# A change to a kernel

A Trainium2 kernel in raw Bass. Each change is traced through the code before it is run; then its result is given, and at the end why.

## The inputs

From the reference program:

~~~python
D_MODEL = 1024
BATCH = 1
SEQ = 512
DEPTH = 1
MEM_LEN = 256
POOL_WINDOWS = (2, 4, 8, 16)
POOL_GROUPS = 4
POOL_GROUP_DIM = D_MODEL // 8
POOL_DIM = POOL_GROUPS * POOL_GROUP_DIM
MLA_HEADS = 8
QK_NOPE_DIM = 128
QK_ROPE_DIM = 64
V_HEAD_DIM = 128
Q_LORA_RANK = 384
KV_LORA_RANK = 256
MLA_V_DIM = MLA_HEADS * V_HEAD_DIM
ROPE_THETA = 10000.0
Q_BLOCK = 128
XATTN_HEADS = 4
XATTN_HEAD_DIM = 128
XATTN_DIM = XATTN_HEADS * XATTN_HEAD_DIM
N_BRANCHES = 3
IN_SPLIT_SIZES = (POOL_DIM, Q_LORA_RANK, KV_LORA_RANK, QK_ROPE_DIM, XATTN_DIM, N_BRANCHES * D_MODEL)
D_IN = sum(IN_SPLIT_SIZES)
N_GROUPS = 4
EXPERTS_PER_GROUP = 8
N_EXPERTS = N_GROUPS * EXPERTS_PER_GROUP
TOP_K = 2
D_EXPERT = D_MODEL // 4
MOE_BLOCK = 128
RMS_EPS = 1e-6
NEG_INF = -1e30
DEPTH_2 = 2
HEAD_DIM = 64
A_Q_HEADS = 8
A_KV_HEADS = 2
WINDOW = 128
B_HEADS = 8
WIN_ROWS = 8
WIN_COLS = 16
QCOLS = 16
KCOLS = QCOLS + WIN_COLS
C_Q_HEADS = 8
C_KV_HEADS = 2
A_Q = A_Q_HEADS * HEAD_DIM
BRANCH_WIDTH = A_Q
def setup_inputs(seed=0):
    out = dict(first_inputs(seed))
    for name, value in second_inputs(seed + 1).items():
        if name != "x":
            out[name + "_2"] = value
    return out
def setup_inputs(seed=0):
    import zlib
    import numpy as np
    out = dict(_drawn_inputs(seed))
    spreads = {}
    factors = {'gate_b': 3.481,
     'q_norm_g': 3.494,
     'mem_norm_g': 3.924,
     'b_router_group': 5.914,
     'b_router_expert': 4.364,
     'ffn1_norm_2': 4.73,
     'mix_norm_2': 8.0,
     'sink_a_2': 8.0,
     'rpb_b_2': 6.037,
     'qnorm_c_2': 8.0,
     'knorm_c_2': 8.0,
     'ffn2_norm_2': 4.974,
     'final_norm_2': 2.728}
    for name, (base, spread) in spreads.items():
        noise = np.random.default_rng([zlib.crc32(name.encode()), seed]).standard_normal(out[name].shape)
        drawn = base * np.exp(spread * noise) if base else spread * noise
        out[name] = __import__('jax').numpy.asarray(drawn.astype(out[name].dtype))
    for name, factor in factors.items():
        out[name] = (out[name] * factor).astype(out[name].dtype)
    return out
~~~

## The kernel

This version passes the check below. Parts that the changes do not touch are left out, as marked.

~~~python
import math
from contextlib import ExitStack, contextmanager
import numpy as np
import concourse.bass as bass
from concourse import mybir
F32 = mybir.dt.float32
F32R = mybir.dt.float32r
I32 = mybir.dt.int32
ALU = mybir.AluOpType
ACT = mybir.ActivationFunctionType
AX = mybir.AxisListType
P = 128
D = 1024
DC = D // P
SEQ = 512
META = 16
L = SEQ + META
MEM = 256
HALF = L // 2
BANK = 512
N_ACC = 4
EPS = 1e-6
# ... lines 23 to 30 left out
EXPERTS = 32
# ... lines 32 to 51 left out
G1 = {}
# ... lines 53 to 55 left out
    G1[_name] = _at
# ... lines 57 to 75 left out
    def next(self, name, k=1):
        self.n[name] = self.n.get(name, 0) + k
        return self.now(name)
# ... lines 79 to 83 left out
    def acc(self, b=None):
        if b is None:
            b, self.turn = self.turn, (self.turn + 1) % N_ACC
        return b, self.next(("acc", b))
    @contextmanager
    def loop(self, eng, times, first=0, **per):
        per = {(("acc", int(k[3:])) if k.startswith("acc") else k): v for k, v in per.items()}
        assert per["panel"] % 2 == 0, "a loop's body takes panels from both slots alike"
        before = dict(self.n)
# ... lines 93 to 128 left out
    def __init__(self, M, scores, lo, hi, turns, values, scale, mode="plain", table=None, head=None,
                 opens=False, closes=False, to=None, sink=None):
        self.M, self.scores, self.lo, self.hi, self.turns, self.values = M, scores, lo, hi, turns, values
        self.scale, self.mode, self.table, self.head = scale, mode, table, head
# ... lines 133 to 139 left out
        self.wide, self.slots, self.stride, self.tiles, self.scale = wide, slots, stride, tiles, scale
# ... lines 141 to 150 left out
def build(nc, mem, x, meta, positions, tables, g1, g2, tab, w8, w11, wexp, y, rows_in, rows_out):
    ctx = ExitStack()
    def sb(name, shape, dt=F32):
        return ctx.enter_context(nc.sbuf_tensor(name, shape, dt))
    def sem(name):
        return ctx.enter_context(nc.semaphore(name))
    with ctx:
        X = sb("X", [P, DC, L])
# ... lines 159 to 162 left out
        merged = sb("merged", [P, DC, L])
# ... lines 164 to 166 left out
        qb = sb("qb", [P, 4, L])
        kb = sb("kb", [P, 2, L])
# ... lines 169 to 173 left out
        t32 = sb("t32", [P, 3, L])
# ... lines 175 to 178 left out
        p1 = sb("p1", [P, N_G1])
        p2 = sb("p2", [P, N_G2])
        weigh = sb("weigh", [P, 2 * 2 + 2 * 2 + 3 * 2])
        sinks = sb("sinks", [P, 8 + 2 + 1])
        stat = sb("stat", [P, 2, AHEAD + 1])
        to_row = sb("to_row", [P, 2 * 4 + OVERFLOW], I32)
        share = sb("share", [P, 2 * 4])
        ps = ctx.enter_context(nc.psum_tensor("ps", [P, 2 * N_ACC, BANK], F32))
        def table(name):
            return const[:, COLUMNS[name][0]:COLUMNS[name][0] + COLUMNS[name][1]]
        ident, ones, pairs = table("ident"), table("ones"), table("pairs")
# ... lines 190 to 205 left out
        acc_full = [sem(f"acc_full{i}") for i in range(N_ACC)]
        acc_free = [sem(f"acc_free{i}") for i in range(N_ACC)]
        src_ready = sem("src_ready")
        squares = sem("squares")
        sums_ready = sem("sums_ready")
        normed_chunk = sem("normed_chunk")
# ... lines 212 to 262 left out
        summed = sem("summed")
        y_ready = sem("y_ready")
        y_out = sem("y_out")
        def acc(b, n):
            return ps[:, 2 * b:2 * b + 2, 0:HALF] if n == L else ps[:, 2 * b, 0:n]
        def as_acc(ap, n):
            return ap.rearrange("p (a c) -> p a c", a=2) if n == L else ap
# ... lines 270 to 336 left out
        inverse = kb[:, 1, :]
# ... lines 338 to 340 left out
        def mla_steps():
            steps = []
            for half in range(2):
                for i in range(4):
                    n = P * (i + 1)
                    tok = slice(P * i, n)
                    steps.append(Step(
                        P, [(qb[:, half, tok], kb[:, half, 0:n], 0), (qb[:, 2 + half, tok], kr[:, 0:n], 0)], 0, n,
# ... lines 349 to 352 left out
        def mem_steps():
            steps = []
            for hd in range(2):
                for i in range(4):
                    steps.append(Step(
                        P, [(qb[:, hd, P * i:P * (i + 1)], kb[:, hd, 0:MEM], 0)], 0, MEM, [0, P],
# ... lines 359 to 366 left out
        e_raw = [stretch(merged, E_COLS * i) for i in range(4)] + [stretch(aux, 0), p_all[:, 0:E_COLS]]
        e_w_hi = [stretch(hid_hi, E_COLS * i) for i in range(E_PANELS)]
        e_w_lo = [stretch(hid_lo, E_COLS * i) for i in range(E_PANELS)]
        x_rows = [stretch(qb, 0), stretch(qb, E_COLS)]
        y_rows = [stretch(kb, 0), stretch(vb, 0)]
# ... lines 372 to 374 left out
            return tile[:, 0:DC, P * (n % 2):P * (n % 2 + 1)]
        def a_part(tile, n):
            return tile[:, 0:2, P * (2 + n % 2):P * (3 + n % 2)]
        def e_act(n):
            return t32[:, n % 2, 0:2 * P]
        def lo_part(n, p):
# ... lines 381 to 386 stand in the diff
        @block.tensor
        def _(pe):
            T = Tally()
            def halves(n):
                return [(0, 0, HALF), (1, HALF, HALF)] if n == L else [(0, 0, n)]
            def panel():
# ... lines 393 to 395 left out
            def take(b=None):
                b, k = T.acc(b)
                pe.wait_ge(acc_free[b], k)
                return b
# ... lines 400 to 403 left out
            def product(b, n, weights, acts, ready=None):
                last = len(weights) - 1
                for k, ((wh, wl), (ah, al)) in enumerate(zip(weights, acts)):
                    if ready is not None:
                        pe.wait_ge(ready[0], ready[1] + k + 1)
                    for i, (u, v) in enumerate(((wh, ah), (wh, al), (wl, ah))):
                        for bank, at, m in halves(n):
                            ins = pe.matmul(ps[:, 2 * b + bank, 0:m], u, v[:, at:at + m],
                                            start=(k == 0 and i == 0), stop=(k == last and i == 2))
                ins.then_inc(acc_full[b], 1)
            def turn_values(vT, tiles):
                pe.wait_ge(raw_q, T.next("raw"))
                b = take()
                for t, (at, _) in enumerate(tiles):
                    ins = pe.transpose(ps[:, 2 * b + t // 4, P * (t % 4):P * (t % 4 + 1)], vT[:, at:at + P], ident)
                ins.then_inc(acc_full[b], 1)
# ... lines 420 to 423 left out
            def norm_sum(n, src=None):
                pe.wait_ge(sums_ready, T.next("sums"))
                b = take()
                src = merged[:, 0, :] if src is None else src
                for bank, at, m in halves(n):
                    ins = pe.matmul(ps[:, 2 * b + bank, 0:m], ones, src[:, at:at + m], start=True, stop=True)
                ins.then_inc(acc_full[b], 1)
            def small(lhs, rhs, n):
                pe.wait_ge(raw_q, T.next("raw"))
                b = take()
                for bank, at, m in halves(n):
                    ins = pe.matmul(ps[:, 2 * b + bank, 0:m], lhs, rhs[:, at:at + m], start=True, stop=True)
                ins.then_inc(acc_full[b], 1)
# ... lines 437 to 439 left out
            def attention(steps):
                pe.wait_ge(q_ready, T.next("q"))
                def scores(t):
# ... lines 443 to 450 left out
                    ins.then_inc(acc_full[b], 1)
                def turn(t):
# ... lines 453 to 458 left out
                    ins.then_inc(acc_full[ACC_T], 1)
                def sum_values(t):
                    s = steps[t]
                    pe.wait_ge(acc_free[ACC_T], turned[t] + 1)
# ... lines 463 to 469 left out
                    if s.closes:
                        ins.then_inc(acc_full[ACC_O], 1)
# ... lines 472 to 482 left out
            def paired_attention(pairs, shape, begun=None):
                scored, turned, exped = T.now("p_max"), T.now("p_turned"), T.now("p_exp")
                copied, inverted = T.now("p_copied"), T.now("p_inverse")
                for b in (0, 1, ACC_T):
                    pe.wait_ge(acc_free[b], T.now(("acc", b)) + 1)
# ... lines 488 to 512 left out
                def values(t):
# ... lines 514 to 527 left out
                    if s.closes:
                        ins.then_inc(acc_full[ACC_O], 1)
# ... lines 530 to 571 left out
            def normed():
# ... lines 573 to 641 left out
            ins.then_inc(acc_full[b], 1)
            pe.wait_ge(ident_ready, 1)
            for t in range(4):
# ... lines 645 to 649 left out
                ins.then_inc(acc_full[t], 1)
# ... lines 651 to 660 left out
            ins.then_inc(acc_full[b], 1)
# ... lines 662 to 668 left out
            def gate_up(n):
# ... lines 670 to 673 left out
                for p in range(4):
                    pe.wait_ge(*lo_part(n, p))
                    for k in (2 * p, 2 * p + 1):
                        cols = slice(BANK * (k % 2), BANK * (k % 2 + 1))
                        wh, wl = e_w_hi[p][:, cols], e_w_lo[p][:, cols]
                        for i, (u, v) in enumerate(((xh, wh), (xl, wh), (xh, wl))):
                            ins = pe.matmul(ps[:, 2, :], u[:, k, :], v, start=k == 0 and i == 0, stop=k == DC - 1 and i == 2)
                    ins.then_inc(up_used if p < 3 else up_full, 1)
            def turn_a(n):
# ... lines 683 to 685 left out
                for f in range(2):
                    ins = pe.transpose(ps[:, 6, P * f:P * (f + 1)], e_act(n)[:, P * f:P * (f + 1)], ident)
                ins.then_inc(a_turned, 1)
            def down_rows(n):
# ... lines 690 to 693 left out
                for f in range(2):
                    pe.wait_ge(*lo_part(n, 4 + f))
                    wh, wl = e_w_hi[4 + f], e_w_lo[4 + f]
                    for i, (u, v) in enumerate(((ah, wh), (al, wh), (ah, wl))):
                        for half in range(2):
                            ins = pe.matmul(ps[:, 4 + half, :], u[:, f, :], v[:, BANK * half:BANK * (half + 1)],
                                            start=f == 0 and i == 0, stop=f == 1 and i == 2)
                    ins.then_inc(y_full if f else down_used, 1)
            for b in range(N_ACC):
                pe.wait_ge(acc_free[b], T.n[("acc", b)] + 1)
# ... lines 704 to 713 left out
            for b in range(N_ACC):
                take(b)
            for t in range(4):
                pe.wait_ge(summed, t + 1)
                for c in range(DC):
# ... lines 719 to 725 stand in the diff
                    T.turn = 0
                    base = T.now("hid")
                    def unit():
                        linear(L, h_all(L))
                        linear(L, h_all(L))
                        T.next("hid")
                    linear(L, h_all(L), ready if g == 0 else None)
                    if g == 0:
                        norm_sum(L)
# ... lines 735 to 743 left out
                    with T.loop(pe, 3, first=2, **FFN_OUT):
# ... lines 745 to 748 left out
            def mixer():
                ready = normed()
                tiles = token_tiles(True)
                for kind in "abc":
                    rot = table("rot32" if kind == "c" else "rot64")
                    if kind == "b":
                        with T.loop(pe, 2, **PAIRED_LOOP):
                            for c in range(2):
                                for one in range(3):
                                    linear(L, h_all(L))
                                def turn_blocks():
                                    pe.wait_ge(raw_q, T.next("raw"))
                                    b = take()
# ... lines 762 to 764 left out
                                    ins.then_inc(acc_full[b], 1)
                                    b = take(ACC_T)
                                    pe.transpose(ps[:, 2 * b, 0:P], t32[:, 0, 0:P], ident).then_inc(acc_full[b], 1)
                                pe.wait_ge(q_ready, T.next("q"))
                                paired_attention(blocked_pairs(), BLOCKED_B, turn_blocks)
                    else:
                        linear(L, h_all(L), ready if kind == "a" else None)
                        if kind == "a":
                            norm_sum(L)
# ... lines 774 to 811 left out
        def _(act):
# ... lines 813 to 817 left out
            def full(b=None):
                b, k = T.acc(b)
                act.wait_ge(acc_full[b], k)
                return b, k
# ... lines 822 to 826 left out
            def root(b, out, n, of):
                act.activation(out, acc(b, n), ACT.Sqrt, bias=table("eps"), scale=1.0 / of).then_inc(acc_free[b], 1)
            def norm(n, n_squares=0, src=None, of=D, to_h=False):
                if n_squares:
                    act.wait_ge(src_ready, T.next("src"))
                    for c in range(n_squares):
                        act.activation(merged[:, c, 0:n], src(c), ACT.Square).then_inc(squares, 1)
                b, k = full()
                root(b, as_acc(t32[:, 1, 0:n], n), n, of)
                if to_h:
                    for c in range(DC):
                        act.wait_ge(normed_chunk, T.next("normed"))
                        act.activation(h_hi[:, c, 0:n], t32[:, 2 * (c % 2), 0:n], ACT.Copy).then_inc(normed_hi, 1)
            def attention(steps):
                act_of = {}
                def exps(t):
# ... lines 843 to 846 left out
                    top, total = stat[0:s.M, 0, at:at + 1], stat[0:s.M, 1, at:at + 1]
                    out = s_sb[0:s.M, at, s.lo:s.hi + (s.sink is not None)]
                    if s.mode == "plain":
                        act.activation(out, acc_flat(b)[0:s.M, s.lo:s.hi], ACT.Exp, bias=top,
                                       scale=s.scale, accum_out=total).then_inc(acc_free[b], 1)
                    else:
                        act.activation(out, out, ACT.Exp, bias=top,
                                       accum_out=total).then_inc(exp_done, 1)
                def turned(t):
# ... lines 856 to 860 left out
                    act.activation(pT[:, t % 2, 0:n, 0:s.M], out, ACT.Copy).then_inc(acc_free[ACC_T], 1)
# ... lines 862 to 868 left out
            def paired_attention(pairs, shape):
                base, turned = T.now("p_max"), T.now("p_turned")
                def exp(t, h):
# ... lines 872 to 875 left out
                    top, total = top_of(t, h)[0:s.M], total_of(t, h)[0:s.M]
                    out = slot_of(shape, t, h)[0:s.M, 0:s.n + (s.sink is not None)]
                    if shape.wide:
                        act.activation(out, scores_of(shape, t, h)[0:s.M, 0:s.n], ACT.Exp, bias=top,
                                       accum_out=total).then_inc(p_exp, 1)
                    else:
                        act.activation(out, out, ACT.Exp, bias=top, scale=-1.0, accum_out=total).then_inc(p_exp, 1)
# ... lines 883 to 889 left out
                def keep_inverse(t):
                    n = BANK if pairs[t].to != "meta" else pairs[t].M
                    full(ACC_O)
                    act.activation(spread[:, 0:n], ps[:, 2 * ACC_O + 1, 0:n], ACT.Copy).then_inc(p_spread, 1)
# ... lines 894 to 905 left out
            def merge(n, deep):
                def gate(d):
                    b, k = last_of_panel()
                    act.wait_ge(gate_used, T.next("gate"))
                    act.wait_ge(acc_free[b], k + 1)
# ... lines 911 to 926 left out
            act.dma_start(p1[:, :], g1).then_inc(const_in, 16)
# ... lines 928 to 943 left out
            act.wait_ge(src_ready, T.next("src"))
# ... lines 945 to 971 left out
            for t in range(4):
                full(t)
                act.activation(h_rows[t], acc_flat(t), ACT.Copy).then_inc(acc_free[t], 1)
            act.drain().then_inc(h_rows_ready, 1)
# ... lines 976 to 990 left out
            def a_part_hi(n):
                act.wait_ge(a_turned, n + 1)
                act.activation(a_part(h_hi, n), ps[:, 6, 0:2 * P].rearrange("p (c q) -> p c q", q=P), ACT.Copy)\
# ... lines 994 to 1002 left out
            for n in range(BLOCKS + 2):
# ... lines 1004 to 1013 left out
                if n < BLOCKS:
# ... lines 1015 to 1017 left out
                    act.activation(s_sb[:, n % 2, 0:2 * P], ps[:, 2, 0:2 * P], ACT.Silu).then_inc(silu_done, 1)
                if n + 1 < BLOCKS:
                    x_part_hi(n + 1)
                    w_part(n + 1, 3)
            for b in range(N_ACC):
# ... lines 1023 to 1039 stand in the diff
                    unit(0, first=g == 0)
                    with T.loop(act, UNITS // 2 - 1, **FFN_IN):
                        unit(1)
                        unit(0)
                    unit(1)
                    unit(0, WIDE)
                    if g < GROUPS - 1:
                        with T.loop(act, 3, first=2, **FFN_OUT):
                            several(2, WIDE)
                        several(2)
                    else:
                        for d in range(DC):
# ... lines 1052 to 1054 left out
                            high_part(d)
            def mixer(layer):
                for kind in "abc":
# ... lines 1058 to 1068 left out
                                T.acc()
                                T.acc(ACC_T)
                                paired_attention(blocked_pairs(), BLOCKED_B)
                    else:
                        def head_root(c):
                            b, k = full()
# ... lines 1075 to 1081 stand in the diff
                            T.acc()
                            for one in range(3):
                                several(1)
                                T.acc()
                            T.acc()
                        else:
# ... lines 1088 to 1094 left out
                            T.acc()
                            T.acc()
                        paired_attention(grouped_pairs(kind), GROUPED_A if kind == "a" else GROUPED_C)
                    merge(L, False)
                for d in range(DC):
                    last_of_panel()
# ... lines 1101 to 1114 stand in the diff
            def full(b=None):
                b, k = T.acc(b)
                ve.wait_ge(acc_full[b], k)
                return b, k
            def skip(b=None):
                return T.acc(b)
            def settle():
                ve.drain()
            def rows(ap, n):
                return as_acc(ap, n)
# ... lines 1125 to 1128 left out
            def norm_tail(n, src, gain, chunks, write):
                b, k = skip()
                ve.wait_ge(acc_free[b], k + 1)
                ve.reciprocal(t32[:, 1, 0:n], t32[:, 1, 0:n])
# ... lines 1133 to 1145 left out
            def add_square(n, src):
                settle()
                tmp, total = t32[:, 1:2, 0:n], merged[:, 0:1, 0:n]
                ve.tensor_tensor(tmp, src, src, ALU.mult)
                settle()
                ve.tensor_tensor(total, total, tmp, ALU.add)
            def norm_of_summed(n, src, gain, write, layer=None):
                ve.drain().then_inc(sums_ready, 1)
# ... lines 1154 to 1156 left out
            def norm(n, src, gain, write, chunks=DC):
                ve.drain().then_inc(src_ready, 1)
                base = T.now("squares")
                T.next("squares", chunks)
                for c in range(1, chunks):
                    if c > 1:
                        settle()
                    ve.wait_ge(squares, base + (c + 1))
                    ins = ve.tensor_tensor(merged[:, 0, 0:n], merged[:, 0, 0:n], merged[:, c, 0:n], ALU.add)
                ins.then_inc(sums_ready, 1)
                norm_tail(n, src, gain, chunks, write)
            def small_norm(n, src, gain, write, chunks):
# ... lines 1169 to 1174 left out
                ins.then_inc(sums_ready, 1)
                norm_tail(n, src, gain, chunks, write)
            def copy(out, n, b=None):
                b, k = full(b)
                ve.tensor_copy(rows(out, n), acc(b, n)).then_inc(acc_free[b], 1)
            def scaled(out, use=None):
                b, k = use or full()
                ve.tensor_tensor(rows(out, L), acc(b, L), rows(inverse, L), ALU.mult).then_inc(acc_free[b], 1)
            def scaled_raw(out, use=None):
                scaled(out, use)
                ve.drain().then_inc(raw_q, 1)
            def invert_root():
                b, k = skip()
                ve.wait_ge(acc_free[b], k + 1)
                ve.reciprocal(inverse, t32[:, 1, :])
                settle()
            def copy_raw(out, n):
                copy(out, n)
                ve.drain().then_inc(raw_q, 1)
            def meta_values(b, bank):
                return ve.tensor_copy(vb_flat[0:META, P * META_TILE:P * (META_TILE + 1)], ps[0:META, 2 * b + bank, 0:P])
            def copy_values():
                b, k = full()
                ve.tensor_copy(vb_flat[:, 0:4 * P], ps[:, 2 * b, :])
                meta_values(b, 1).then_inc(acc_free[b], 1)
            def rotated(v, tmp, n, outs):
                b, k = full()
                ve.tensor_tensor(rows(tmp, n), acc(b, n), rows(cs[:, 1, 0:n], n), ALU.mult).then_inc(acc_free[b], 1)
# ... lines 1203 to 1207 left out
            def attention(steps, kind, base=0):
                def first(t):
# ... lines 1210 to 1215 left out
                    if s.mode == "plain":
                        ve.tensor_reduce(stat_max, scores[:, s.lo:s.hi], AX.X, ALU.max)
                        settle()
                        ve.tensor_scalar(stat_max, stat_max, -s.scale, None, ALU.mult).then_inc(max_ready, 1)
                        return
                    ve.scalar_tensor_tensor(out[:, s.lo:s.hi], scores[:, s.lo:s.hi], s.scale, s.table,
                                            ALU.mult, ALU.add).then_inc(acc_free[b], 1)
                    settle()
                    ve.tensor_reduce(stat_max, out[:, s.lo:s.hi], AX.X, ALU.max, negate=True).then_inc(max_ready, 1)
                def second(t):
                    s = steps[t]
                    at = t % (AHEAD + 1)
                    if s.mode == "plain":
                        b, k = firsts[t]
                        ve.wait_ge(acc_free[b], k + 1)
                    else:
                        ve.wait_ge(exp_done, T.next("exp"))
                    total = stat[0:s.M, 1, at:at + 1]
# ... lines 1234 to 1236 left out
                    ve.tensor_scalar(out, out, total, None, ALU.mult).then_inc(probs_ready, 1)
# ... lines 1238 to 1255 left out
            def paired_attention(pairs, shape, where, begun=None):
                scored, turned, exped, kept = T.now("p_scores"), T.now("p_turned"), T.now("p_exp"), T.now("p_spread")
                def first(t, h):
# ... lines 1259 to 1261 left out
                    if shape.wide:
                        ve.tensor_reduce(top, scores, AX.X, ALU.max, negate=True).then_inc(p_max, 1)
# ... lines 1264 to 1274 left out
                def invert(t):
# ... lines 1276 to 1278 left out
                    ve.reciprocal(weigh[0:s.M, to:to + 2], weigh[0:s.M, at:at + 2]).then_inc(p_inverse, 1)
# ... lines 1280 to 1286 left out
                def weigh_out(t):
# ... lines 1288 to 1291 left out
                    ve.tensor_tensor(weighted[:, 0, 0:n], ps[:, 2 * b, 0:n], spread[:, 0:n], ALU.mult)\
                      .then_inc(acc_free[b], 1)
# ... lines 1294 to 1322 left out
            def merge(n, deep, bias, branch, into):
                with T.loop(ve, 2, **(MERGE8 if deep else MERGE4)) as i:
                    def gate(d):
                        b, k = full()
                        if bias:
                            col = G1["gate_b"] + DC * branch
                            ve.tensor_scalar(t32[:, d % 2, 0:n], acc(b, n), p1[:, bass.ds(i * 4 + (col + d), 1)], None,
                                             ALU.add).then_inc(acc_free[b], 1)
# ... lines 1331 to 1334 left out
                    def up(d, g):
# ... lines 1336 to 1339 left out
                        ve.tensor_tensor(rows(tmp, n), acc(b, n), rows(s_sb[:, d % 2, 0:n], n), ALU.mult)\
                          .then_inc(acc_free[b], 1)
# ... lines 1342 to 1344 left out
                        ve.tensor_tensor(merged[at], merged[at], tmp, ALU.add).then_inc(gate_used, 1)
# ... lines 1346 to 1356 left out
            def add_to_x(n, d, factor=1.0, cols=slice(0, L), b=None):
# ... lines 1358 to 1363 left out
                if factor == 1.0:
                    ve.tensor_tensor(x_d, x_d, src, ALU.add).then_inc(acc_free[b], 1)
                else:
                    ve.scalar_tensor_tensor(x_d, src, factor, x_d, ALU.mult, ALU.add).then_inc(acc_free[b], 1)
            def x_seq(c):
# ... lines 1369 to 1371 left out
            def route():
# ... lines 1373 to 1380 left out
                D = s_sb[:, 1, 0:per * EXPERTS]
                both = s_sb[:, 1, 128:128 + 2 * per * EXPERTS]
# ... lines 1383 to 1404 left out
                ve.tensor_tensor(lg, ps[:, 2 * b, 0:per * n].rearrange("p (t n) -> p t n", t=per),
                                 same(p1[:, G1["router_b"]:G1["router_b"] + n], n), ALU.add).then_inc(acc_free[b], 1)
# ... lines 1407 to 1419 left out
                ve.drain().then_inc(max_ready, 1)
# ... lines 1421 to 1471 left out
                ve.tensor_tensor(D, ranks, D, ALU.add).then_inc(acc_free[b], 1)
# ... lines 1473 to 1483 left out
            def h_parts(n):
# ... lines 1485 to 1489 left out
                def write(c, v, g, r):
                    ve.scalar_tensor_tensor(t32[:, 2 * (c % 2), 0:n], v, g, r, ALU.mult, ALU.mult)\
                      .then_inc(normed_chunk, 1)
# ... lines 1493 to 1546 left out
            ve.drain().then_inc(src_ready, 1)
            with T.loop(ve, 2, **MEM_LOOP) as g:
# ... lines 1549 to 1552 left out
                for hd in range(2):
                    b, k = full()
                    ve.tensor_copy(vb[:, hd, 0:2, :], ps[:, 2 * b, 0:2 * P].rearrange("p (t c) -> p t c", c=P))\
                      .then_inc(acc_free[b], 1)
                ve.drain().then_inc(q_ready, 1)
# ... lines 1558 to 1564 left out
            ve.drain().then_inc(raw_q, 1)
# ... lines 1566 to 1575 left out
            with T.loop(ve, MLA_PAIRS, **MLA_LOOP) as g:
# ... lines 1577 to 1583 left out
                for half in range(2):
                    b, k = full()
                    ve.tensor_copy(vb[:, half, 0:4, :], ps[:, 2 * b, :].rearrange("p (t c) -> p t c", c=P))\
                      .then_inc(acc_free[b], 1)
                rotated(t32[:, 2, 0:SEQ], s_sb[:, 1, 0:SEQ], SEQ,
                       [(low, qb[low, 2, 0:SEQ]), (high, qb[high, 3, 0:SEQ])])
                ve.drain().then_inc(q_ready, 1)
# ... lines 1591 to 1611 left out
            for g in range(4):
                b, k = full(ACC_O)
                y_g = t32[:, 0, 0:SEQ]
                ve.tensor_scalar(y_g, acc(b, SEQ), p_of((p1, G1["pool_scale"]), g), None, ALU.mult)
                settle()
                two_parts(hid_hi[:, O4 + g, 0:SEQ], hid_lo[:, O4 + g, 0:SEQ], y_g, acc_free[b])
                settle()
            merge(SEQ, False, True, 0, True)
            ve.memset(merged[:, 0, :], 0.0)
            for d in range(DC):
                add_to_x(SEQ, d, cols=slice(META, L))
                add_square(SEQ, X[:, d:d + 1, META:L])
            ve.tensor_scalar(ident_r, ident, 1.0, None, ALU.mult).then_inc(ident_ready, 1)
            norm_of_summed(SEQ, x_seq, (p1, G1["ffn"]), h_parts(SEQ))
            ve.wait_ge(route_in, 16)
            ve.drain().then_inc(moe_go, 1)
# ... lines 1628 to 1636 left out
            def a_part_lo(n):
                ve.wait_ge(a_hi_done, n + 1)
                ve.tensor_tensor(a_part(h_lo, n), ps[:, 6, 0:2 * P].rearrange("p (c q) -> p c q", q=P),
# ... lines 1640 to 1643 left out
            for n in range(BLOCKS + 1):
# ... lines 1645 to 1650 left out
                if n < BLOCKS:
# ... lines 1652 to 1654 left out
                    ve.tensor_tensor(e_act(n), ps[:, 2, 2 * P:4 * P], s_sb[:, n % 2, 0:2 * P], ALU.mult).then_inc(a_done, 1)
                if n + 1 < BLOCKS:
                    x_part_lo(n + 1)
                    w_part_lo(n + 1, 3)
            settle()
            for t in range(4):
                first, second = picked[0][t], picked[1][t]
                ve.wait_ge(picked_in[t], 32)
# ... lines 1663 to 1676 stand in the diff
                ve.tensor_tensor(h_lo[:, d, :], t32[:, 2 * (d % 2), :], h_hi[:, d, :].bitcast(F32),
                                 ALU.subtract).then_inc(h_ready, 1)
            def next_chunk(d, gain):
                settle()
                ve.tensor_scalar(t32[:, 2 * (d % 2), :], X[:, d, :], p_of(gain, d), None, ALU.mult).then_inc(normed_chunk, 1)
                gained[d] = T.next("normed")
                if d:
                    low_part(d - 1)
                add_square(L, X[:, d:d + 1, :])
                if d == DC - 1:
                    ve.drain().then_inc(sums_ready, 1)
                    low_part(d)
                    settle()
            def ffn(gain):
                for g in range(GROUPS):
                    T.turn = 0
                    def unit(j, c, first=False):
                        use = full()
                        if first:
                            invert_root()
                        scaled(s_sb[:, j, 0:L], use)
                        b, k = full()
# ... lines 1699 to 1701 left out
                        ve.tensor_tensor(as_acc(t32[:, j, 0:L], L), acc(b, L), as_acc(s_sb[:, j, 0:L], L), ALU.mult)\
                          .then_inc(acc_free[b], 1)
                        settle()
                        ve.tensor_tensor(v, v, kb[:, 1:2, :], ALU.mult)
# ... lines 1706 to 1715 left out
                    unit(0, UNITS - 1)
                    if g < GROUPS - 1:
                        with T.loop(ve, 3, first=2, **FFN_OUT) as i:
                            add_to_x(L, i * 2, 0.5)
                            add_to_x(L, i * 2 + 1, 0.5)
# ... lines 1721 to 1727 stand in the diff
                            add_to_x(L, d, 0.5, b=2 + d % 2 if d < DC - 2 else None)
                            next_chunk(d, gain)
            def mixer():
                ve.tensor_scalar(sinks[:, 0:10], p2[:, G2["sink"]:G2["sink"] + 10], -1.0, None, ALU.mult)
                ve.tensor_scalar(sinks[:, 10:11], p2[:, G2["qn"]:G2["qn"] + 1], 64 ** -0.5, None, ALU.mult)
# ... lines 1733 to 1735 left out
                for kind in "abc":
                    if kind == "b":
                        with T.loop(ve, 2, **PAIRED_LOOP) as g:
                            for c in range(2):
                                v_raw = t32[:, 0, :]
                                scaled(kb[:, 0, :])
                                b, k = full()
                                ve.scalar_tensor_tensor(rows(v_raw, L), acc(b, L), 64 ** -0.5, rows(inverse, L),
                                                        ALU.mult, ALU.mult).then_inc(acc_free[b], 1)
                                settle()
                                ve.tensor_copy(qb[:, 0, META:L].rearrange("p (b r c) -> p b r c", b=4, c=WIN_COLS),
                                               blocks_first(v_raw[:, META:L]))
                                ve.tensor_copy(qb[:, 0, 0:META], v_raw[:, 0:META])
                                ve.drain().then_inc(q_ready, 1)
# ... lines 1750 to 1755 left out
                                ve.drain().then_inc(raw_q, 1)
                                for half in range(2):
                                    ve.wait_ge(tab_in[half], T.next("tab%d" % half) * 16)
                                def block_values():
                                    b, k = full()
                                    ve.tensor_copy(vb_flat[:, 0:8 * P], acc_flat(b)).then_inc(acc_free[b], 1)
                                    b, k = full(ACC_T)
                                    meta_values(b, 0).then_inc(acc_free[b], 1)
                                    ve.drain().then_inc(q_ready, 1)
# ... lines 1765 to 1776 left out
                    def head_norm(c, use):
                        b, k = use
                        ve.wait_ge(acc_free[b], k + 1)
                        ve.reciprocal(squares_of(c), squares_of(c))
                        settle()
                        gain = sinks[:, 10:11] if c else p2[:, G2["kn"]:G2["kn"] + 1]
# ... lines 1783 to 1785 left out
                    def rotate(c):
                        rotated(t32[:, c % 3, :], s_sb[:, 1, 0:L], L,
                                [(slice(0, P), qb[:, c - 1, :] if c else kb[:, 0, :])])
                        settle()
                    if kind == "a":
                        use = full()
                        invert_root()
                        ve.memset(merged[:, :, :], 0.0)
# ... lines 1794 to 1802 left out
                    else:
# ... lines 1804 to 1808 left out
                        head_norm(0, skip())
# ... lines 1810 to 1812 left out
                        for c in range(3):
                            sums = skip()
# ... lines 1815 to 1819 left out
                        sums = skip()
# ... lines 1821 to 1823 left out
                    ve.tensor_copy(qm.rearrange("p (a c) -> p a c", c=META), qb[:, 0:4, 0:META]).then_inc(q_ready, 1)
                    def chunks(to):
                        if to == "meta":
                            return ((slice(None), slice(O4, O4 + 4), slice(0, META)),
                                    weighted[:, 0, 0:4 * META].rearrange("p (a c) -> p a c", c=META))
                        return (slice(None), slice(O4 + to, O4 + to + 1), slice(META, L)), weighted[:, :, 0:BANK]
# ... lines 1830 to 1846 stand in the diff
                mixer()
                ffn((p2, G2["next"]))
            def write_y(c, v, g, r):
                ve.scalar_tensor_tensor(merged[:, c, 0:SEQ], v[:, META:L], g, r[:, META:L], ALU.mult, ALU.mult)\
                  .then_inc(y_ready, 1)
            norm_tail(L, x_all, (p1, G1["final2"]), DC, write_y)
        @block.gpsimd
        def _(pool):
            T = Tally()
            pool.sem_inc(lo_done, 2)
            def low_part(width):
                m = T.n.get("panel", 0)
                slot = m % 2
                pool.wait_ge(hi_done, T.next("panel"))
                cols = slice(0, width * P)
                pool.tensor_tensor(w_lo[:, slot, cols], raw[:, slot, cols], w_hi[:, slot, cols].bitcast(F32),
                                   ALU.subtract).then_inc(lo_done, 1)
            def several(n, width=PANEL):
                with T.loop(pool, n // 2, panel=2):
                    low_part(width)
                    low_part(width)
# ... lines 1868 to 1900 left out
        def _(sp):
            T = Tally()
            sp.dma_start(X[:, :, META:L], x).then_inc(const_in, 16)
            sp.dma_start(X[:, :, 0:META], meta).then_inc(const_in, 16)
            sp.dma_start(flat(qb[:, :, :])[:, 0:DC * MEM], mem).then_inc(const_in, 16)
# ... lines 1906 to 1969 left out
            for c in range(DC):
                sp.wait_ge(y_ready, c + 1)
                sp.dma_start(y[:, c, :], merged[:, c, 0:SEQ]).then_inc(y_out, 16)
# ... lines 1973 to 2011 left out
    after = np.where(p[None, :] <= p[:, None], 0, NEG)
    put("causal", np.concatenate([np.zeros((P, SEQ - P)), after], axis=1))
    before = np.where(p[None, :] >= p[:, None], 0, NEG)
# ... lines 2015 to 2113 left out
def expert_panels(a):
    out = []
    for e in range(EXPERTS):
        both = np.concatenate([a["w_gate_e"][0][e], a["w_up_e"][0][e]], axis=1)
# ... lines 2118 to 2129 left out
    which = []
# ... lines 2131 to 2139 left out
    which = np.concatenate(which, axis=1)
# ... lines 2141 to 2174 left out
~~~

## The check

Each version is built for the chip and then run in the instruction-level simulator with its race detector on. The run must end, and the outputs must be finite and agree with the reference within bounds. A version can fail by a data race, a semaphore race, a deadlock, NaN or inf, wrong values, a read of memory that it has not written, or a refusal by the build. The simulator fills memory that was never written with NaN and refuses most reads of bytes that still belong to an earlier tile.

## Change 1, to the kernel above

~~~diff
--- before.py
+++ after.py
@@ -381,6 +381,9 @@
             return (e_lo_up, 4 * n + p + 1) if p < 4 else ((e_lo_down_pool, e_lo_down_dve)[p - 4], n + 1)
         def hi_part(n, p):
             return (e_hi_up, 4 * n + p + 1) if p < 4 else (e_hi_down, 2 * n + p - 3)
+        last_root = qb[:, 3, 0:SEQ]
+        def last_squares(c):
+            return merged[:, c, :] if c else kb[:, 0, :]
         def squares_of(c):
             return s_sb[:, 2 * (c % 2), 0:L]
         block = ctx.enter_context(nc.Block())
@@ -719,7 +722,11 @@
                     ins = pe.transpose(ps[:, c, P * t:P * (t + 1)], picked[0][t][:, P * c:P * (c + 1)], ident)
                     if t == 3 and c % 2:
                         ins.then_inc(acc_full[c // 2], 1)
-            norm_sum(SEQ)
+            b = take()
+            for c in range(DC):
+                pe.wait_ge(squares, 2 * DC + c + 1)
+                ins = pe.matmul(ps[:, 2 * b, 0:SEQ], ones, last_squares(c)[:, META:L], start=c == 0, stop=c == DC - 1)
+            ins.then_inc(acc_full[b], 1)
             def ffn():
                 ready = normed()
                 for g in range(GROUPS):
@@ -1023,17 +1030,19 @@
                 T.acc(b)
             for one in range(2):
                 split(PANELS_1 + one, PANELS_1 // 2)
-            norm(SEQ, DC, lambda c: X[:, c, META:L])
             def high_part(d):
                 act.wait_ge(normed_chunk, T.next("normed"))
                 act.activation(h_hi[:, d, :], t32[:, 2 * (d % 2), :], ACT.Copy).then_inc(normed_hi, 1)
+            def sum_root():
+                b, k = full()
+                act.activation(as_acc(t32[:, 1, :], L), acc(b, L), ACT.Sqrt, scale=1.0 / D).then_inc(acc_free[b], 1)
             def ffn():
                 for g in range(GROUPS):
                     T.turn = 0
                     def unit(j, then=PANEL, first=False):
                         b, k = last_of_panel(then=then)
                         if first:
-                            norm(L)
+                            sum_root()
                         act.wait_ge(acc_free[b], k + 1)
                         act.activation(s_sb[:, j, 0:L], s_sb[:, j, 0:L], ACT.Silu).then_inc(silu_ready, 1)
                         last_of_panel(then=then)
@@ -1075,7 +1084,7 @@
                             root(b, as_acc(squares_of(c), L), L, 64)
                         several(1)
                         if kind == "a":
-                            norm(L)
+                            sum_root()
                         several(2)
                         if kind == "a":
                             T.acc()
@@ -1101,14 +1110,19 @@
                     high_part(d)
             act.dma_start(masks[:, :], tables[:, COLUMNS["band"][0]:COLUMNS["band"][0] + COLUMNS["band"][1]])\
                .then_inc(table_in, 16)
-            for d in range(DC):
-                high_part(d)
+            for c in range(DC):
+                if c % 2 == 0:
+                    act.wait_ge(src_ready, T.next("src"))
+                act.activation(last_squares(c), X[:, c, :], ACT.Square).then_inc(squares, 1)
+                high_part(c)
+            b, k = full()
+            root(b, last_root, SEQ, D)
             with T.loop(act, LAYERS, **LAYER_LOOP) as layer:
                 act.dma_start(p2[:, :], g2[bass.ds(layer, 1), :, :].rearrange("h p n -> (h p) n")).then_inc(layer_in, 16)
                 ffn()
                 mixer(layer)
                 ffn()
-            norm(L)
+            sum_root()
         @block.vector
         def _(ve):
             T = Tally()
@@ -1663,14 +1677,6 @@
                 ve.tensor_scalar(first, first, share[:, t:t + 1], None, ALU.mult)
                 settle()
                 ve.scalar_tensor_tensor(first, second, share[:, 4 + t:5 + t], first, ALU.mult, ALU.add).then_inc(summed, 1)
-            for b in range(N_ACC):
-                full(b)
-                x_two = X[:, 2 * b:2 * b + 2, META:L]
-                ve.tensor_tensor(x_two, x_two, ps[:, 2 * b:2 * b + 2, :], ALU.add).then_inc(acc_free[b], 1)
-            def in_place(c, v, g, r):
-                ve.scalar_tensor_tensor(v, v, g, r, ALU.mult, ALU.mult)
-            norm(SEQ, x_seq, (p1, G1["final"]), in_place)
-            settle()
             gained = {}
             def low_part(d):
                 ve.wait_ge(normed_hi, gained[d])
@@ -1721,7 +1727,7 @@
                         add_to_x(L, 6, 0.5)
                         add_to_x(L, 7, 0.5)
                     else:
-                        ve.memset(merged[:, 0, :], 0.0)
+                        ve.memset(merged[:, 0, :], EPS * D / P)
                         for d in range(DC):
                             if d == DC - 2:
                                 T.turn = 0
@@ -1830,17 +1836,52 @@
                     paired_attention(grouped_pairs(kind), GROUPED_A if kind == "a" else GROUPED_C, chunks)
                     continue_with(kind)
                 settle()
-                ve.memset(merged[:, 0, :], 0.0)
+                ve.memset(merged[:, 0, :], EPS * D / P)
                 for d in range(DC):
                     add_to_x(L, d)
                     next_chunk(d, (p2, G2["ffn2"]))
             def continue_with(kind):
                 merge(L, False, False, 0, kind == "c")
+            both, weight = share[:, 0:DC], sinks[:, 0:DC]
+            final, first = p1[:, G1["final"]:G1["final"] + DC], p1[:, G1["ffn1"]:G1["ffn1"] + DC]
+            settle()
+            ve.tensor_tensor(both, final, first, ALU.mult)
+            ve.tensor_tensor(weight, final, final, ALU.mult)
+            settle()
+            ve.tensor_scalar(weight, weight, EPS, None, ALU.add)
+            total = merged[:, 0, :]
+            for c in range(DC):
+                if c % 2 == 0:
+                    b = c // 2
+                    full(b)
+                    if c == 0:
+                        ve.memset(total[:, 0:META], EPS * D / P)
+                        ve.memset(total[:, META:L], EPS * EPS * D / P)
+                    x_two = X[:, c:c + 2, META:L]
+                    ve.tensor_tensor(x_two, x_two, ps[:, c:c + 2, :], ALU.add).then_inc(acc_free[b], 1)
+                    ve.drain().then_inc(src_ready, 1)
+                h = t32[:, 2 * (c % 2), :]
+                ve.tensor_scalar(h[:, 0:META], X[:, c, 0:META], first[:, c:c + 1], None, ALU.mult)
+                ve.tensor_scalar(h[:, META:L], X[:, c, META:L], both[:, c:c + 1], None, ALU.mult).then_inc(normed_chunk, 1)
+                gained[c] = T.next("normed")
+                if c:
+                    low_part(c - 1)
+                ve.wait_ge(squares, T.next("squares"))
+                sq = last_squares(c)
+                ve.tensor_tensor(total[:, 0:META], total[:, 0:META], sq[:, 0:META], ALU.add)
+                ve.scalar_tensor_tensor(total[:, META:L], sq[:, META:L], weight[:, c:c + 1], total[:, META:L], ALU.mult, ALU.add)
+                settle()
+            ve.drain().then_inc(sums_ready, 1)
+            low_part(DC - 1)
+            b, k = skip()
+            ve.wait_ge(acc_free[b], k + 1)
+            ve.reciprocal(last_root, last_root)
+            settle()
+            for c in range(DC):
+                ve.scalar_tensor_tensor(X[:, c, META:L], X[:, c, META:L], final[:, c:c + 1], last_root, ALU.mult, ALU.mult)
+            settle()
             ve.memset(qb[:, :, :], 0.0)
             ve.memset(vb[:, :, :, :], 0.0)
-            ve.memset(merged[:, 0, :], 0.0)
-            for c in range(DC):
-                next_chunk(c, (p1, G1["ffn1"]))
             with T.loop(ve, LAYERS, **LAYER_LOOP):
                 ve.wait_ge(layer_in, T.next("layer") * 16)
                 ffn((p2, G2["mix"]))
~~~

### Trace

1. Hunks in order.
   - Names `last_root` (`qb[:,3,0:512]`) and `last_squares(c)` (`kb[:,0,:]` for c=0, else `merged[:,c,:]`) are added.
   - PE replaces `norm_sum(SEQ)` by eight accumulating `ones` matmuls, each behind a `squares` wait.
   - ACT drops `norm(SEQ, DC, ...)`, adds `sum_root` (Sqrt without bias, into `t32[:,1]`), and uses it in `ffn`, in the mixer and at the end. It interleaves Square with `high_part`, then calls `root` into `last_root`.
   - DVE drops the MoE add and the in-place final norm. Two memsets become `EPS * D / P`.
   - DVE adds a block on `share`, `sinks`, `merged[:,0]`, `t32`, `X` and `qb`.

2. Algebra. With f the final gain and g the ffn1 gain, the second norm's input is x·f·r1, where 1/r1² = mean(x²)+eps. The joint factor is 1/sqrt(mean(x²f²) + eps·(mean(x²)+eps)), that is mean(x²(f²+eps)) + eps². The code sets `weight` = f²+EPS and seeds sequence columns with `EPS * EPS * D / P`; 128 partitions times that, over D, gives EPS². Meta columns take EPS·8 per partition, so eps after the sum. `both` = f·g for the sequence and `first` = g for meta tokens, which never had the final norm. The arithmetic agrees.

3. Does any `sum_root` lack its eps? Its sums come from the new block, from the end of `ffn` and from the end of the mixer; all three are now seeded with EPS·8. The last `sum_root()` follows the second `ffn`, whose seed also changed. No consumer lost eps. Square and Silu already run without a bias argument.

4. Counts.
   - `sums_ready`: the old block gave two (the norm, then the last `next_chunk`) and PE took two. The new block gives one drain, taken by `norm_sum(L)` in `ffn`.
   - `src_ready`: DVE drains at c=0,2,4,6 and ACT takes four.
   - `normed_chunk`: eight each side. `squares`: ACT gives eight.
   - Accumulators: after the four transposed ones PE does one `take()`, ACT one `full()`, DVE one `skip()`, as the removed norm did.

5. PE waits for the literal `2 * DC + c + 1`, i.e. 17 to 24, while DVE uses its tally. Is 16 the count before? The earlier `norm` calls lie in left-out lines. The input has a D-wide x and a D-wide memory to norm, which fits 8+8, and `add_square` increments nothing. The literal is not contradicted, but the printed lines do not prove it.

6. Could the handshake lock?
   - c=0: DVE passes `full(0)`, adds, drains; ACT squares, then waits in `high_part(0)`; DVE issues h and `normed_chunk`, waits squares 17, adds, settles.
   - c=1: ACT squares unprompted; DVE issues h, calls `low_part(0)` with `normed_hi` given, then waits 18.
   - c=4: DVE's `full(2)` needs only PE transposes already past `summed`.
   - c=7: after `low_part(6)` and the last sum, the drain is issued, and `low_part(7)` is met by ACT's last `high_part`.
   - PE then has all squares, ACT roots, and DVE passes `acc_free`. `take()` waits for a bank DVE frees at c=6, before DVE waits for the root of the sum. No cycle appears.

7. The removed code waited for all four `full(b)` before any square. Now DVE starts after `acc_full[0]`, which comes with transpose t=3, c=1, while PE still reads `picked[0][3]` columns 256 to 1023. Can an early write hit it? The location of `picked` is in left-out lines. If it is `merged` at 1024·t, tile 3 is columns 3072 to 4095. `merged[:,1]` to `merged[:,4]` end at 2640. `merged[:,5]` spans 2640 to 3167, touching tile 3 only in its first 96 columns, consumed by transpose c=0. `merged[:,6]` and `[:,7]` are written after `full(3)`. Tiles 0 to 2 were read before, since the Trainium skill (TensorE page) states that matmuls complete in program order. The same spacing is harmless in `h_hi`. `kb[:,0]` held `y_rows[0]`, which must be in DRAM before the gather behind `picked_in`. No printed line shows a clash.

8. PSUM: DVE adds banks c, c+1 behind `full(c//2)` while PE moves to later banks, as in the removed loop. The new sum uses one bank of 512 fp32 values, one start and one stop, after `acc_free`. ACT reads it after `acc_full`. DVE only waits then. No two engines share a bank at once.

9. DVE hazards. `both` and `weight` are settled before use; `weight` += EPS is followed by a drain at c=0. The memsets of `total` precede that drain too. X's add is drained before h reads it. `total` gets two disjoint updates and then `settle()`. `t32[:,0]` is rewritten at c=2 after `low_part(0)` at c=1, which itself waited for ACT. `low_part(c-1)` reads a tile settled one trip earlier.

10. h is written by two instructions, and only the second (512 columns) increments `normed_chunk`. Can ACT see meta columns unwritten? The Trainium skill (PSUM page) says the VectorE queue is strict FIFO and attached updates fire at completion; the 16-column write goes first and ends before the 512-column one. The kernel often uses a drain in such places, so this is a small residual risk with a detector.

11. Reuse at the end. `last_root` is written after all PE work on `qb`; DVE takes its reciprocal behind `acc_free`, settles, scales X, settles, then clears `qb`. ACT's reads of X ended with squares 24, which DVE awaited. PE's reads of `kb[:,0]` and `merged[:,1..7]` end before `acc_full`, hence before DVE proceeds. `sinks` is rewritten by the mixer much later. `share` was last read by DVE, before a `settle()`.

12. Operands: `sinks` has 11 columns and `share` 8, both at least 8; all data is fp32 in SBUF, with one PSUM input per DVE instruction. `D` inside the ACT block is the module's 1024, since the local `D` belongs to `route`.

13. The riskiest access is the early square into `merged` while transposes of t=3 run, closed by the pairwise `full(b)` and PE order under the layout tested in step 7. Unprinted: the literal 16 and the place of `picked`. The forecast is a pass.

Verdict before the run: it passes the check (chance of passing: 77 in 100).

### Result

The version passed the check.

## Why change 1 passed

A near version failed with a data race:

~~~text
RaceCondition: Single-core race (core 0)
WRITE(share) without proper synchronization with prior op READ(share) which is DVE instruction #993, but this WRITE is only synchronized with DVE instructions through #992.
Prior Instruction I-18448 : DVE TensorScalarPtr out=[dt.float32@merged_set+3072:[[4224, 128], [1, 1024]]] in=[dt.float32@p_all_set:[[1536, 128], [1, 1024]], dt.float32@share_set+7:[[8, 128], [1, 1]], dt.float32@merged_set+3072:[[4224, 128], [1, 1024]]] op0=AluOpType.mult reverse0=False op1=AluOpType.add reverse1=False apply_transpose=False is_tensor_scalar_addr=False is_scalar_tensor_tensor=True is_tensor_tensor_scan=False negate_second_output=False  update:S[summed]++1
[cut]
~~~

From that version to this one:

~~~diff
--- before.py
+++ after.py
@@ -1845,4 +1845,5 @@
             both, weight = share[:, 0:DC], sinks[:, 0:DC]
             final, first = p1[:, G1["final"]:G1["final"] + DC], p1[:, G1["ffn1"]:G1["ffn1"] + DC]
+            settle()
             ve.tensor_tensor(both, final, first, ALU.mult)
             ve.tensor_tensor(weight, final, final, ALU.mult)
@@ -1879,4 +1880,5 @@
             for c in range(DC):
                 ve.scalar_tensor_tensor(X[:, c, META:L], X[:, c, META:L], final[:, c:c + 1], last_root, ALU.mult, ALU.mult)
+            settle()
             ve.memset(qb[:, :, :], 0.0)
             ve.memset(vb[:, :, :, :], 0.0)
~~~

The most fragile spot is the reuse of `share` as scratch. The last combine, at t=3, reads `share[:, 4 + t:5 + t]`, column 7, as a scalar; `both = share[:, 0:DC]` then overwrites columns 0 to 7 on the same engine. The bare `settle()` before `ve.tensor_tensor(both, final, first, ALU.mult)` is a DVE drain and separates them.

The near version lacks that line, and also the `settle()` before `ve.memset(qb[:, :, :], 0.0)`, which guards the reads of `last_root` in `qb` and which the printed message does not concern. Its message names the prior read exactly: an operand `share_set+7` in an instruction updating `summed`, which is that combine. The later write was ordered only through #992, while the read is #993. The printed part of the message does not name its instruction, but the `both` product is the only write to `share` that the changed code makes after that combine. The rule, that DVE program order alone does not order these accesses, comes from the message; the Trainium skill (VectorE page) states the related rule for a same-engine read after a write.

The old code had the X adds and a drain there, and did not reuse `share`.

The early squares into `merged` also hold: each pair follows `full(b)`, and PE matmuls complete in order. The eps algebra balances: 128 partitions times 8·EPS, over 1024, is EPS.

The trace in hindsight. Step 11 decided it: "`share` was last read by DVE, before a `settle()`" is exactly the pair in the near version's message, though it gets half a line and the riskiest access is put at `merged`. Step 3 is false in one detail: it says that all three sums are seeded with EPS·8, but the new block seeds its sequence columns with `EPS * EPS * D / P` and carries the other eps term in `weight`, as step 2 says. Its conclusion, that no consumer lost eps, still holds.

Steps 5 and 7 rested on left-out lines. The pass supports the literal 16, and the message prints `merged_set+3072` with 1024 columns for t=3, the layout step 7 assumed. Step 10's doubt, two h writes with one increment, raised nothing in the simulator; a chip was not run.

To carry over. When a change turns a small buffer into scratch on the same engine that last read it, find that last read, scalar operands included, and check that a drain or a wait stands between it and the first new write.
